# Pacing of the modulation-vector work through the layer-0 convolution loop

A Trainium2 kernel in Tile, reviewed for correctness before it was run.

## The reference

~~~python
import jax, jax.numpy as jnp
from jax import lax
import numpy as np
D_MODEL = 1024
BATCH = 1
SEQ = 1024
DEPTH = 2
GRID_W = 64
CTX_LEN = 256
N_MIXERS = 2
D_FF = 4 * D_MODEL
CONV_W = 3
ML_HEADS = 8
ML_DV = D_MODEL // ML_HEADS
ML_DQK = ML_DV // 2
ML_QK_COLS = 2 * ML_HEADS * ML_DQK
ML_QKV_COLS = ML_QK_COLS + ML_HEADS * ML_DV
ML_PROJ_COLS = ML_QKV_COLS + ML_HEADS * ML_DV
ML_CHUNK = 128
EPS = 1e-6
N_CONV_LAYERS = (DEPTH + N_MIXERS - 1) // N_MIXERS
N_MLSTM_LAYERS = DEPTH // N_MIXERS
kernel_name = 'hybrid_shortconv_mlstm_dit'
def _rmsnorm(x, w):
    x32 = x.astype(jnp.float32)
    y = x32 * lax.rsqrt(jnp.mean(x32 * x32, axis=-1, keepdims=True) + EPS)
    return y.astype(x.dtype) * w
def _modulate(h, shift, scale):
    return h * (1 + scale) + shift
def _dwconv_centred(u, w, axis):
    n = u.shape[axis]
    half = CONV_W // 2
    pad = [(0, 0)] * u.ndim
    pad[axis] = (half, CONV_W - 1 - half)
    up = jnp.pad(u, pad)
    out = w[0] * lax.slice_in_dim(up, 0, n, axis=axis)
    for j in range(1, CONV_W):
        out = out + w[j] * lax.slice_in_dim(up, j, j + n, axis=axis)
    return out
def _short_conv_mixer(h, w_in, conv_w, w_out, rows):
    bsz, t_len, d = h.shape
    b_gate, c_gate, u = jnp.split(h @ w_in, 3, axis=-1)
    u = c_gate * u
    if rows is None:
        y = _dwconv_centred(u, conv_w, axis=1)
    else:
        y = _dwconv_centred(u.reshape(bsz, rows, GRID_W, d), conv_w, axis=2).reshape(bsz, t_len, d)
    return (b_gate * y) @ w_out
def _sqrelu_mlp(h, w1, w2):
    return jnp.square(jax.nn.relu(h @ w1)) @ w2
def _mlstm_inputs(h, w_qkvo, w_if, b_if, with_o):
    bsz, t_len, _ = h.shape
    p = h @ (w_qkvo if with_o else w_qkvo[:, :ML_QKV_COLS])
    q = p[..., :ML_HEADS * ML_DQK]
    k = p[..., ML_HEADS * ML_DQK:ML_QK_COLS]
    v = p[..., ML_QK_COLS:ML_QKV_COLS]
    o = p[..., ML_QKV_COLS:] if with_o else None
    def heads(a, dh):
        return a.reshape(bsz, t_len, ML_HEADS, dh).transpose(0, 2, 1, 3).astype(jnp.float32)
    q = heads(q, ML_DQK) * (ML_DQK ** -0.5)
    k = heads(k, ML_DQK)
    v = heads(v, ML_DV)
    g = (jnp.einsum('btd,rdg->rbgt', h, w_if) + b_if[:, None, :, None]).astype(jnp.float32)
    ig = g[:, :, :ML_HEADS]
    lf = jax.nn.log_sigmoid(g[:, :, ML_HEADS:])
    return q, k, v, o, ig, lf
def _mlstm_scan(q, k, v, ig, lf, state, with_output):
    bsz, nh, t_len, _ = q.shape
    dv = v.shape[-1]
    nc = t_len // ML_CHUNK
    def chunks(a):
        a = a.reshape(a.shape[:2] + (nc, ML_CHUNK) + a.shape[3:])
        return jnp.moveaxis(a, 2, 0)
    xs = (chunks(q), chunks(k), chunks(v), chunks(ig), chunks(lf))
    tri = jnp.tril(jnp.ones((ML_CHUNK, ML_CHUNK), dtype=bool))
    def body(carry, inp):
        c_mat, n_vec, m = carry
        qc, kc, vc, ic, fc = inp
        b = jnp.cumsum(fc, axis=-1)
        out = None
        if with_output:
            logd = b[..., :, None] - b[..., None, :] + ic[..., None, :]
            logd = jnp.where(tri, logd, -jnp.inf)
            inter = b + m[..., None]
            m_t = jnp.maximum(inter, jnp.max(logd, axis=-1))
            s = jnp.einsum('bhtd,bhsd->bhts', qc, kc) * jnp.exp(logd - m_t[..., None])
            w_inter = jnp.exp(inter - m_t)
            num = jnp.einsum('bhts,bhsv->bhtv', s, vc) + w_inter[..., None] * jnp.einsum('bhtd,bhdv->bhtv', qc, c_mat)
            den = jnp.sum(s, axis=-1) + w_inter * jnp.einsum('bhtd,bhd->bht', qc, n_vec)
            out = num / jnp.maximum(jnp.abs(den), jnp.exp(-m_t))[..., None]
        b_last = b[..., -1]
        dec = b_last[..., None] - b + ic
        m_new = jnp.maximum(b_last + m, jnp.max(dec, axis=-1))
        wk = jnp.exp(dec - m_new[..., None])
        a = jnp.exp(b_last + m - m_new)
        c_new = a[..., None, None] * c_mat + jnp.einsum('bhsd,bhsv->bhdv', kc * wk[..., None], vc)
        n_new = a[..., None] * n_vec + jnp.einsum('bhs,bhsd->bhd', wk, kc)
        return (c_new, n_new, m_new), out
    state, hs = lax.scan(body, state, xs)
    if with_output:
        hs = jnp.moveaxis(hs, 0, 2).reshape(bsz, nh, t_len, dv)
    return hs, state
def _mlstm_readout(h, o, norm_w, w_out):
    bsz, nh, t_len, dv = h.shape
    h = h.transpose(0, 2, 1, 3)
    h = h * lax.rsqrt(jnp.mean(h * h, axis=-1, keepdims=True) + EPS)
    h = h.reshape(bsz, t_len, nh * dv).astype(o.dtype) * norm_w
    return (jax.nn.sigmoid(o) * h) @ w_out
def _mlstm_mixer(hx, hc, w_qkvo, w_if, b_if, norm_w, w_out, ctx_out):
    qx, kx, vx, ox, igx, lfx = _mlstm_inputs(hx, w_qkvo, w_if, b_if, True)
    qc, kc, vc, oc, igc, lfc = _mlstm_inputs(hc, w_qkvo, w_if, b_if, ctx_out)
    bsz = hx.shape[0]
    zero = (jnp.zeros((bsz, ML_HEADS, ML_DQK, ML_DV), jnp.float32),
            jnp.zeros((bsz, ML_HEADS, ML_DQK), jnp.float32),
            jnp.zeros((bsz, ML_HEADS), jnp.float32))
    hx_sum = 0.0
    hc_sum = 0.0
    for r in range(2):
        if r == 0:
            flip = lambda a: a
        else:
            flip = lambda a: jnp.flip(a, axis=2)
        hc_r, st = _mlstm_scan(flip(qc), flip(kc), flip(vc), flip(igc[r]), flip(lfc[r]), zero, ctx_out)
        hx_r, _ = _mlstm_scan(flip(qx), flip(kx), flip(vx), flip(igx[r]), flip(lfx[r]), st, True)
        hx_sum = hx_sum + flip(hx_r)
        if ctx_out:
            hc_sum = hc_sum + flip(hc_r)
    yx = _mlstm_readout(hx_sum, ox, norm_w, w_out)
    yc = _mlstm_readout(hc_sum, oc, norm_w, w_out) if ctx_out else None
    return yx, yc
def setup_inputs(seed: int = 0) -> dict:
    key = jax.random.key(seed)
    ks = jax.random.split(key, 20)
    f32 = jnp.float32
    def nrm(k, shape, fan_in):
        return jax.random.normal(k, shape, f32) * (fan_in ** -0.5)
    x = jax.random.normal(ks[0], (BATCH, SEQ, D_MODEL), f32)
    c = jax.random.normal(ks[1], (BATCH, D_MODEL), f32)
    ctx = jax.random.normal(ks[2], (BATCH, CTX_LEN, D_MODEL), f32)
    c_ctx = jax.random.normal(ks[3], (D_MODEL,), f32)
    norm_w = 1.0 + 0.02 * jax.random.normal(ks[4], (DEPTH, 4, D_MODEL), f32)
    mod_w = nrm(ks[5], (DEPTH, D_MODEL, 6 * D_MODEL), D_MODEL)
    mod_b = 0.01 * jax.random.normal(ks[6], (DEPTH, 6 * D_MODEL), f32)
    mlp_w1 = nrm(ks[7], (DEPTH, D_MODEL, D_FF), D_MODEL)
    mlp_w2 = nrm(ks[8], (DEPTH, D_FF, D_MODEL), D_FF)
    conv_w_in = nrm(ks[9], (N_CONV_LAYERS, D_MODEL, 3 * D_MODEL), D_MODEL)
    conv_w = nrm(ks[10], (N_CONV_LAYERS, CONV_W, D_MODEL), CONV_W)
    conv_w_out = nrm(ks[11], (N_CONV_LAYERS, D_MODEL, D_MODEL), D_MODEL)
    ml_w_qkvo = nrm(ks[12], (N_MLSTM_LAYERS, D_MODEL, ML_PROJ_COLS), D_MODEL)
    ml_w_if = nrm(ks[13], (N_MLSTM_LAYERS, 2, D_MODEL, 2 * ML_HEADS), D_MODEL)
    ig_b = 0.1 * jax.random.normal(ks[14], (N_MLSTM_LAYERS, 2, ML_HEADS), f32)
    fg_b = jnp.linspace(3.0, 6.0, ML_HEADS, dtype=f32) + 0.1 * jax.random.normal(ks[15], (N_MLSTM_LAYERS, 2, ML_HEADS), f32)
    ml_b_if = jnp.concatenate([ig_b, fg_b], axis=-1)
    ml_norm_w = 1.0 + 0.02 * jax.random.normal(ks[16], (N_MLSTM_LAYERS, ML_HEADS * ML_DV), f32)
    ml_w_out = nrm(ks[17], (N_MLSTM_LAYERS, ML_HEADS * ML_DV, D_MODEL), ML_HEADS * ML_DV)
    return {'x': x, 'c': c, 'ctx': ctx, 'c_ctx': c_ctx, 'norm_w': norm_w, 'mod_w': mod_w, 'mod_b': mod_b,
            'mlp_w1': mlp_w1, 'mlp_w2': mlp_w2, 'conv_w_in': conv_w_in, 'conv_w': conv_w,
            'conv_w_out': conv_w_out, 'ml_w_qkvo': ml_w_qkvo, 'ml_w_if': ml_w_if, 'ml_b_if': ml_b_if,
            'ml_norm_w': ml_norm_w, 'ml_w_out': ml_w_out}
def reference(x, c, ctx, c_ctx, norm_w, mod_w, mod_b, mlp_w1, mlp_w2, conv_w_in, conv_w, conv_w_out,
              ml_w_qkvo, ml_w_if, ml_b_if, ml_norm_w, ml_w_out):
    rows = x.shape[1] // GRID_W
    silu_c = jax.nn.silu(c)[:, None, :]
    silu_cc = jax.nn.silu(c_ctx)
    cx = ctx
    for i in range(DEPTH):
        last = i == DEPTH - 1
        kind = i % N_MIXERS
        j = i // N_MIXERS
        nw = norm_w[i]
        mx = jnp.split(silu_c @ mod_w[i] + mod_b[i], 6, axis=-1)
        hx = _modulate(_rmsnorm(x, nw[0]), mx[0], mx[1])
        need_ctx = (not last) or kind == 1
        if need_ctx:
            mc = jnp.split(silu_cc @ mod_w[i] + mod_b[i], 6, axis=-1)
            hc = _modulate(_rmsnorm(cx, nw[0]), mc[0], mc[1])
        if kind == 0:
            yx = _short_conv_mixer(hx, conv_w_in[j], conv_w[j], conv_w_out[j], rows)
            yc = _short_conv_mixer(hc, conv_w_in[j], conv_w[j], conv_w_out[j], None) if not last else None
        else:
            yx, yc = _mlstm_mixer(hx, hc, ml_w_qkvo[j], ml_w_if[j], ml_b_if[j], ml_norm_w[j], ml_w_out[j],
                                  not last)
        x = x + mx[2] * _rmsnorm(yx, nw[1])
        x = x + mx[5] * _rmsnorm(_sqrelu_mlp(_modulate(_rmsnorm(x, nw[2]), mx[3], mx[4]), mlp_w1[i], mlp_w2[i]), nw[3])
        if not last:
            cx = cx + mc[2] * _rmsnorm(yc, nw[1])
            cx = cx + mc[5] * _rmsnorm(_sqrelu_mlp(_modulate(_rmsnorm(cx, nw[2]), mc[3], mc[4]), mlp_w1[i], mlp_w2[i]), nw[3])
    return x
_drawn_inputs = setup_inputs
def setup_inputs(seed=0):
    import zlib
    import numpy as np
    out = dict(_drawn_inputs(seed))
    spreads = {}
    factors = {}
    for name, (base, spread) in spreads.items():
        noise = np.random.default_rng([zlib.crc32(name.encode()), seed]).standard_normal(out[name].shape)
        drawn = base * np.exp(spread * noise) if base else spread * noise
        out[name] = __import__('jax').numpy.asarray(drawn.astype(out[name].dtype))
    for name, factor in factors.items():
        out[name] = (out[name] * factor).astype(out[name].dtype)
    return out
~~~

## The kernel before

This version read memory that it had not written, or went out of bounds:

~~~text
RuntimeError: Attempt to read data for sbuf tensor AB_69 (id: 10) accessed memory that's uninitialized
~~~

Parts that the change does not touch are left out, as marked.

~~~python
from contextlib import ExitStack
import concourse.bass as bass
import concourse.tile as tile
from concourse import mybir
from concourse.masks import make_identity
from concourse._compat import with_exitstack
F32 = mybir.dt.float32
F32R = mybir.dt.float32r
AF = mybir.ActivationFunctionType
ALU = mybir.AluOpType
PSUM = bass.MemoryType.PSUM
P = 128
D = 1024
KD = D // P
CTX = 256
SEQ = 1024
TOK = CTX + SEQ
NT = TOK // P
NCT = CTX // P
DFF = 4096
EPS = 1e-6
HEADS = 8
PASSES = ((0, 0), (0, 1), (1, 0))
C_NORM = 0
C_MODB = 64
C_CONV = 160
C_MLN = 184
C_C = 192
C_GB = 208
N_COLS = 209
# ... lines 31 to 50 left out
):
    nc = tc.nc
    pool = lambda name, **kw: tc.tile_pool(name=name, reuse_waits="tile", **kw)
    cpool = ctx.enter_context(pool("const", bufs=1))
    ident = cpool.tile([P, P], F32, name="ident")
    make_identity(nc, ident)
    cols = cpool.tile([P, N_COLS], F32, name="cols")
    nc.sync.dma_start(cols, cols_in)
    sel = cpool.tile([4, 2], F32, name="sel")
    nc.vector.tensor_add(sel, ident[0:4, 0:4:2], ident[0:4, 1:4:2])
    mhalf = cpool.tile([P, 8], F32, name="mhalf")
    nc.gpsimd.memset(mhalf, -0.5)
    AB = cpool.tile([P, 2, 2, 2, 2, 8], F32, name="AB")
    hold = {}
    def new_hT(es):
        hold["hT"] = es.enter_context(pool("hT", bufs=1, side="right")).tile([P, KD, 2, TOK], F32R, name="hT")
# ... lines 67 to 80 left out
    NA = 8
# ... lines 82 to 85 left out
    def slot(shape):
        pl, i = ring["slots"][ring["n"] % len(ring["slots"])]
        ring["n"] += 1
        return pl.tile(shape, F32R, tag=f"w{i}", name=f"w{i}")
# ... lines 90 to 94 left out
    def load_w(src, rp=rawp):
        n = src.shape[-1]
        raw = rp.tile([P, 1024], F32, tag="raw", name="raw")[:, 0:n]
# ... lines 98 to 104 left out
    def mm_feat(ps, w, t0, n):
        for k in range(KD):
            for i, (a, b) in enumerate(PASSES):
                nc.tensor.matmul(
                    ps,
                    w[a][:, k * P : (k + 1) * P],
                    hold["hT"][:, k, b, t0 : t0 + n],
                    start=(k == 0 and i == 0),
                    stop=(k == KD - 1 and i == 2),
                )
    sig = small.tile([P, 16], F32, tag="sig", name="sig", bufs=1)
    nc.scalar.activation(sig, cols[:, C_C : C_C + 16], AF.Sigmoid)
    sil = cpool.tile([P, 16], F32, name="sil")
    nc.vector.tensor_mul(sil, sig, cols[:, C_C : C_C + 16])
    c4 = cpool.tile([P, KD, 4], F32R, name="c4")
    sil4 = cpool.tile([P, KD, 4], F32, name="sil4")
    nc.gpsimd.memset(sil4, 0.0)
    DIRECT = (0, 1, 2, 3)
# ... lines 123 to 127 left out
    def mod_cols(l, p, src, nv, tp):
# ... lines 129 to 136 left out
        cc = small.tile([P, 2, 8], F32, tag="cc", name="cc", bufs=2)
# ... lines 138 to 141 left out
        g = small.tile([P, 2, 8], F32, tag="cc", name="g", bufs=2)
        nc.vector.tensor_mul(g[:, 0:nv], cc[:, 0:nv], nw)
        pt = tp.tile([P, 512], F32, tag="tp", name="pg")
        nc.tensor.transpose(pt[0 : 8 * nv, 0:P], g[:, 0:nv].rearrange("p v k -> p (v k)"), ident)
        gr = small.tile([16, P], F32, tag="gr", name="gr", bufs=1)
        nc.scalar.copy(gr[0 : 8 * nv], pt[0 : 8 * nv, 0:P])
        nc.sync.dma_start(gate_d[l, n, 0:nv].rearrange("v (k c) -> (v k) c", c=P), gr[0 : 8 * nv])
    def mod_chunk(kk, tp, P0, rps):
        srcs = [mod0[kk, :, h * 1024 : (h + 1) * 1024] for h in range(2)]
        ps = tp.tile([P, 512], F32, tag="tp", name="mod")
        if kk in DIRECT:
            ws = [rps[h].tile([P, 1024], F32, tag="raw", name="raw") for h in range(2)]
            for h in range(2):
                nc.sync.dma_start(ws[h], srcs[h])
            parts = [(sil4[:, k, :], ws[k // 4]) for k in range(KD)]
        else:
            ws = [load_w(srcs[h], rps[h]) for h in range(2)]
            parts = [(c4[:, k, :], ws[k // 4][a]) for k in range(KD) for a in range(2)]
        for i, (cc, w) in enumerate(parts):
            k = i * KD // len(parts)
            nc.tensor.matmul(
                ps[0:4, 0:256],
                cc,
                w[:, (k % 4) * 256 : (k % 4 + 1) * 256],
                start=(i == 0),
                stop=(i == len(parts) - 1),
            )
        row = P0.tile([4, 256], F32, tag="row", name="row")
# ... lines 170 to 177 left out
        cc = small.tile([P, 2], F32, tag="cc0", name="cc0", bufs=2)
        nc.vector.tensor_add(cc, ps[:, 258:260], mb(1))
        nc.vector.scalar_tensor_tensor(AB[:, 0, 0, 0, :, kk], cc, 1.0, nw, ALU.add, ALU.mult)
    def mod_dve(l, p, tp, MD):
        nv = 2 if l == 0 or p < 2 else 1
        ac = [MD.tile([P, D], F32, tag=f"macc{v}", name="macc") for v in range(nv)]
        def rows(k):
            raw = MD.tile([P, D], F32, tag="mraw", name="mraw", bufs=2)
            nc.sync.dma_start(raw, mod_w[l, k * P : (k + 1) * P, p * D : (p + 1) * D])
            for v in range(nv):
                s = sil[:, v * 8 + k : v * 8 + k + 1]
                if k == 0:
                    nc.vector.tensor_scalar(ac[v], raw, s, None, ALU.mult)
                else:
                    nc.vector.scalar_tensor_tensor(ac[v], raw, s, ac[v], ALU.mult, ALU.add)
        mc = small.tile([P, 2, 8], F32, tag="mc", name="mc", bufs=2)
        def column(v):
            for h in range(2):
                pt = tp.tile([P, 512], F32, tag="tp", name="pm")
# ... lines 197 to 205 left out
    def rstd_of(ss, n, scale=1.0 / D):
        r = small.tile([P, 8], F32, tag="rstd", name="rstd", bufs=8)
# ... lines 208 to 210 left out
    def unit(xt, xn, jk):
        ss = small.tile([P, 1], F32, tag="ss", name="ss")
# ... lines 213 to 215 left out
    def pre_norm(xts, xns, junk, t, l, n, T, tp):
        for xt, xn, jk in zip(xts, xns, junk):
            unit(xt, xn, jk)
        nt = len(xts)
        W = nt * P
        per = 512 // W
        v = 1 if t < NCT else 0
        T0 = t * P
        def rest(tp=tp, tag="tp"):
            for k0 in range(0, KD, per):
                pt = tp.tile([P, 512], F32, tag=tag, name="pt")
                val = T.tile([P, per, W], F32, tag="val", name="val")
# ... lines 228 to 243 left out
    def post_norm(ys, xsrc, G, T, tt):
        xt = T.tile([P, D], F32, tag="xt", name="xt")
        nc.sync.dma_start(xt, xsrc)
        ss = small.tile([P, 2], F32, tag="ss2", name="ss2")
        for h in range(2):
            nc.scalar.activation(tt[:, h * 512 : (h + 1) * 512], ys[h], AF.Square, accum_out=ss[:, h : h + 1])
        s1 = small.tile([P, 1], F32, tag="ss", name="s1")
# ... lines 251 to 257 left out
    class Gates:
        def __init__(self, T, l, n):
            self.T, self.l, self.n, self.v = T, l, n, None
        def __call__(self, t):
            v = 1 if t < NCT else 0
            if v != self.v:
                self.v = v
                self.G = self.T.tile([P, D], F32, tag="G", name="G", bufs=1)
                nc.sync.dma_start(self.G, gate_d[self.l, self.n, v].partition_broadcast(P))
            return self.G
    PIECE = {1: 0, 2: 1, 4: 2, 5: 3, 6: 4, 7: 5, 3: 6}
# ... lines 269 to 273 left out
    def pre_norm2(xns, t, l, tp):
        v = 1 if t < NCT else 0
        def rest(A, c0, pl, tag, m):
            for k0 in range(0, 4, m):
                val, S = [pl.tile([P, 4, m, P], F32, tag=tag, name=nm, bufs=4 if l and m == 1 else 3) for nm in ("val2", "S2")]
                for kk in range(m):
                    pt = tp.tile([P, 512], F32, tag="tp", name="pt2")
# ... lines 281 to 285 left out
                    for j in range(2):
                        k = k0 + kk + 4 * j
                        nc.scalar.activation(
                            val[:, 1:3, kk] if j else val[:, 0::3, kk],
                            pt[:, j * 256 : (j + 1) * 256].rearrange("p (i c) -> p i c", c=P),
                            AF.Identity,
# ... lines 292 to 300 left out
    def out_proj(l, zsrc, held, wsrc, tiles, xsrc, xdst, T, X, Z, acc, tp, G, A, early):
        ws = [load_w(wsrc[k * P : (k + 1) * P, :]) for k in range(KD)]
        later, xns, left = None, [], []
        for t in tiles:
            zs = Z.tile([P, 2, KD, P], F32R, tag="zs", name="zs")
            last = held(t)
            nz = KD - len(last)
            zt = (Z if l else rawp).tile([P, nz * P if l else 1024], F32, tag="zt" if l else "raw", name="zt")
            zt = zt[:, 0 : nz * P].rearrange("p (k c) -> p k c", c=P)
# ... lines 310 to 314 left out
            ps = [acc.tile([P, 512], F32, tag="acc", name=f"op{h}") for h in range(2)]
            for k in range(KD):
                for h in range(2):
                    for i, (a, b) in enumerate(PASSES):
                        nc.tensor.matmul(
                            ps[h],
                            zs[:, a, k, :],
                            ws[k][b][:, h * 512 : (h + 1) * 512],
                            start=(k == 0 and i == 0),
                            stop=(k == KD - 1 and i == 2),
                        )
            if later is not None:
                later()
            tt = X.tile([P, D], F32, tag="xn", name="tt", bufs=4)
# ... lines 329 to 331 left out
            ss = small.tile([P, 1], F32, tag="ss", name="ss")
# ... lines 333 to 335 left out
            xns.append(tt)
            if len(xns) == 2:
                i = (t - tiles[0]) // 2
                rest = pre_norm2(xns, t - 1, l, tp)
                xns = []
                if i < early:
                    later = lambda rest=rest, i=i: rest(A, i * P, T, "xt", 2)
                else:
                    left.append(lambda A, rest=rest, i=i: rest(A, (i - early) * P, X, "vs", 1))
        return left
    NQ = DFF // P // 2
    def up_weights(l, q, M=None):
        raw = []
        for j in range(2):
            r = rawp.tile([P, 1024], F32, tag="raw", name="raw")
# ... lines 351 to 353 left out
        if M is None:
            tw = rawp.tile([P, 1024], F32, tag="raw", name="tw0")
            t2, t3 = tw[:, 0:512], tw[:, 512:1024]
        else:
            t2, t3 = [M.tile([P, 512], F32, tag="tw", name="tw", bufs=2) for _ in range(2)]
# ... lines 359 to 370 left out
    def up_group(l, q, w, A, n, c0, pl, acc):
        def prod(ps, i, first):
            for k in range(4):
                for j, (a, b) in enumerate(PASSES):
                    nc.tensor.matmul(
                        ps,
                        w[i][:, a, k * P : (k + 1) * P],
                        A[:, PIECE[i], b, k, :],
                        start=(first and k == 0 and j == 0),
                        stop=(k == 3 and j == 2),
                        skip_group_check=not first,
                    )
        bank = lambda nm: acc.tile([P, 512], F32, tag="acc", name=nm)[:, 0:n]
        st = pl.tile([P, 7, n], F32, tag="st7", name="st7", bufs=1)
        r11, r12, r22, c21, u2 = [st[:, i] for i in (0, 1, 2, 5, 6)]
        X, Y, Z, W = bank("psX"), bank("psY"), bank("psZ"), bank("psW")
# ... lines 387 to 410 left out
    def down_sums(l, k, M):
        r = []
        for j in range(2):
            r.append(M.tile([P, 1024], F32, tag=f"rw{j}", name="rw", bufs=1))
            nc.sync.dma_start(r[j], w2[l, (2 * k + j) * P : (2 * k + j + 1) * P, :])
        (b11, b12), (b21, b22) = [(x[:, 0:512], x[:, 512:1024]) for x in r]
        t3 = M.tile([P, 512], F32, tag="tw", name="t3", bufs=2)
# ... lines 418 to 425 left out
    def mlp_up(l, As, sX, left, S1, acc):
# ... lines 427 to 434 left out
        with pool("M", bufs=1, side="right") as M:
# ... lines 436 to 439 left out
            for q in range(2, NQ):
                w = up_weights(l, q, M)
                for _ in range(2 if q in (6, 10) else 1):
                    down_sums(l, sums_due, M)
                    sums_due += 1
                both = [(A0, n0, 0, S1), (A1, n1, n0, M)]
                for A, n, c0, pl in both if q < NQ - 1 else both[::-1]:
                    up_group(l, q, w, A, n, c0, pl, acc)
    def mlp_down(l, pairs, xsrc, finish, T, H, Y, acc, G, side=()):
        NP = len(pairs)
        quarter = lambda nm: Y.tile([P, NP, 512], F32, name=nm)
        p1, u2, u4, c22 = quarter("p1"), quarter("u2"), quarter("u4"), quarter("c22")
        def w_piece(i, k):
            row = lambda j: w2[l, (2 * k + j) * P : (2 * k + j + 1) * P, :]
            src = {1: row(0)[:, 0:512], 2: row(1)[:, 0:512], 3: row(1)[:, 512:1024]}
            r = rawp.tile([P, 1024], F32, tag="raw", name="raw2")[:, 0:512]
            nc.sync.dma_start(r, src[i] if i in src else t_d[l, k, :, {4: 0, 6: 1, 5: 2, 7: 3}[i]])
            return piece(r)
        def h_piece(src, shape):
            n = shape[0] * (shape[1] if len(shape) > 1 else 1)
            r = H.tile([P, NP * P], F32, tag="hr", name="hr", bufs=3)[:, 0:n]
            h = H.tile([P, 2, NP * P], F32R, tag="hp", name="hp", bufs=4)[:, :, 0:n]
            dst = r if len(shape) == 1 else r.rearrange("p (k c) -> p k c", c=P)
            nc.sync.dma_start(dst, src)
            nc.scalar.copy(h[:, 0], r)
            nc.vector.tensor_sub(h[:, 1], r, h[:, 0].bitcast(F32))
            return h
        def mm(ps, h, o, w, first, last):
            for j, (a, b) in enumerate(PASSES):
                nc.tensor.matmul(
                    ps, h[:, a, o : o + P], w[:, b], start=(first and j == 0), stop=(last and j == 2)
                )
        add = nc.vector.tensor_add
        def evict(i, p, ps):
# ... lines 474 to 485 left out
            elif i == 2:
                add(p1[:, p], ps, p1[:, p])
            else:
                add(u4[:, p], ps, u4[:, p])
                todo.append(lambda: done(pairs[p][0], [p1[:, p], u4[:, p]]))
        def done(t, ys):
            tt = T.tile([P, D], F32, tag="tmp", name="tt")
            xt = post_norm(ys, xsrc(t), G(t), T, tt)
            nxt = finish(t, xt, tt)
            if nxt is not None:
                rests.append(nxt)
        def step():
            if rests:
                rests.pop(0)()
            elif todo:
                todo.pop(0)()
        todo, rests = list(side), []
        for i in (1, 6, 5, 7, 4, 2, 3):
            ps = [acc.tile([P, 512], F32, tag="acc", name="psd") for _ in pairs]
            full = NQ // 2 if i == 3 else NQ
            for k in range(full):
                w = w_piece(i, k)
                h = h_piece(hid_d[l, PIECE[i], k, :, 0 : NP * P], [NP * P])
                for p in range(NP):
                    mm(ps[p], h, p * P, w, k == 0, k == NQ - 1)
                if k % 3 != 2:
                    step()
            if full < NQ:
                ws = [w_piece(i, k) for k in range(full, NQ)]
                for p in range(NP):
                    for k0 in range(full, NQ, 4):
                        src = hid_d[l, PIECE[i], k0 : k0 + 4, :, p * P : (p + 1) * P].rearrange("k p n -> p k n")
                        h = h_piece(src, [4, P])
                        for k in range(k0, k0 + 4):
                            mm(ps[p], h, (k - k0) * P, ws[k - full], False, k == NQ - 1)
                    evict(i, p, ps[p])
                    if p:
                        step()
                        step()
            else:
                for p in range(NP):
                    evict(i, p, ps[p])
        while todo:
            todo.pop(0)()
        return rests
    def tok(a):
        return lambda t: a[t * P : (t + 1) * P, :]
    def src0(t):
        return cx[t * P : (t + 1) * P, :] if t < NCT else x[(t - NCT) * P : (t - NCT + 1) * P, :]
    GROUPS = ((0, 256), (256, 512), (768, 512))
    all_tiles = list(range(NT))
    x_tiles = all_tiles[NCT:]
    sT = ExitStack()
    new_hT(sT)
    T = sT.enter_context(pool("T0", bufs=2, side="right"))
    with ExitStack() as s0:
        sB = ExitStack()
        ringB = sB.enter_context(pool("ringB", bufs=1))
        set_ring(ringB, 8)
        zlast = sB.enter_context(pool("zlast", bufs=1)).tile([P, TOK], F32, name="zlast")
        sC = ExitStack()
        C = sC.enter_context(pool("conv", bufs=2))
        def conv_c(psc, n):
            c = C.tile([P, 512], F32, tag="c", name="c")
            nc.scalar.copy(c[:, 0:n], psc[:, 0:n])
            return c
        def conv_y(psu, c, m, t0, n):
            cw = [cols[:, C_CONV + j * 8 + m : C_CONV + j * 8 + m + 1] for j in range(3)]
            u = C.tile([P, 512], F32, tag="u", name="u", bufs=1)
            nc.vector.tensor_mul(u[:, 0:n], psu[:, 0:n], c[:, 0:n])
            y = C.tile([P, 512], F32, tag="y", name="y")
            row = CTX if t0 == 0 else 64
            ur = u[:, 0:n].rearrange("p (r w) -> p r w", w=row)
            yr = y[:, 0:n].rearrange("p (r w) -> p r w", w=row)
            nc.scalar.activation(y[:, 0:n], u[:, 0:n], AF.Identity, scale=cw[1])
            nc.vector.scalar_tensor_tensor(
                yr[:, :, 1:row], ur[:, :, 0 : row - 1], cw[0], yr[:, :, 1:row], ALU.mult, ALU.add
            )
            nc.vector.scalar_tensor_tensor(
                yr[:, :, 0 : row - 1], ur[:, :, 1:row], cw[2], yr[:, :, 0 : row - 1], ALU.mult, ALU.add
            )
            return y
        def conv_z(psb, y, m, t0, n):
            z = zlast[:, t0 : t0 + n] if m == KD - 1 else C.tile([P, 512], F32, tag="z", name="z")[:, 0:n]
            nc.vector.tensor_mul(z, psb[:, 0:n], y[:, 0:n])
            if m < KD - 1:
                nc.sync.dma_start(zd[m, :, t0 : t0 + n], z)
        def conv_mm(w, t0, n, name):
            ps = acc.tile([P, 512], F32, tag="acc", name=name)
            mm_feat(ps[:, 0:n], w, t0, n)
            return ps
        with pool("P0", bufs=2) as P0:
            junk = P0.tile([P, D], mybir.dt.bfloat16, tag="junk", name="junk", bufs=1)
            xt0 = []
            def fetch(tiles):
                for t in tiles:
                    tag, bufs = (("xt", 2), ("xt", 2), ("tmp", 3), ("tmp", 3), ("tmp", 3), ("G", 1))[t % 6]
                    xt = T.tile([P, D], F32, tag=tag, name="xt0", bufs=bufs)
                    nc.sync.dma_start(xt, src0(t))
                    xt0.append(xt)
            def modulated(kk):
                pt = tp.tile([P, 512], F32, tag="tp", name="pt0")
                for t in range(4):
                    nc.tensor.transpose(pt[:, t * P : (t + 1) * P], xt0[t][:, kk * P : (kk + 1) * P], ident)
                val = T.tile([P, 512], F32, tag="val", name="val0")
                for v, sl in ((1, slice(0, CTX)), (0, slice(CTX, 512))):
                    nc.scalar.activation(
                        val[:, sl],
                        pt[:, sl],
                        AF.Identity,
                        scale=AB[:, 0, 0, 0, v, kk : kk + 1],
                        bias=AB[:, 0, 0, 1, v, kk : kk + 1],
                    )
                hT = hold["hT"]
                nc.vector.tensor_copy(hT[:, kk, 0, 0:512], val)
                nc.vector.tensor_sub(hT[:, kk, 1, 0:512], val, hT[:, kk, 0, 0:512].bitcast(F32))
            ws = []
            ps0 = [[acc.tile([P, 512], F32, tag="acc", name=f"ps0{g}{i}") for i in range(3)] for g in range(2)]
            def conv_k(k):
                for g in range(2):
                    for j in range(3):
                        for i, (a, b) in enumerate(PASSES):
                            nc.tensor.matmul(
                                ps0[g][j][:, 0:256],
                                ws[j][a][:, k * P : (k + 1) * P],
                                hold["hT"][:, k, b, g * 256 : (g + 1) * 256],
                                start=(k == 0 and i == 0),
                                stop=(k == KD - 1 and i == 2),
                            )
            slots = ring["slots"]
            for kk in range(KD):
                ring["slots"] = slots[6:]
                mod_chunk(kk, tp, P0, (rawp, P0))
                if kk < 2:
                    fetch((2 * kk, 2 * kk + 1))
                elif kk < 5:
                    ring["slots"], n = slots[0:6], ring["n"]
                    ring["n"] = 2 * (kk - 2)
                    ws.append(load_w(cin[(1, 2, 0)[kk - 2] * KD]))
                    ring["n"] = n
                elif kk == 5:
                    fetch((4, 5))
                if kk == 1:
                    for t in range(4):
                        unit(xt0[t], xt0[t], junk)
                if kk > 1:
                    if kk == 2:
                        modulated(0)
                        modulated(1)
                    modulated(kk)
                if kk == 5:
                    for k in range(kk):
                        conv_k(k)
                if kk > 5:
                    conv_k(kk - 1)
            ring["slots"], ring["n"] = slots, 6
            conv_k(KD - 1)
            for g in range(2):
                c = conv_c(ps0[g][0], 256)
                y = conv_y(ps0[g][1], c, 0, g * 256, 256)
                conv_z(ps0[g][2], y, 0, g * 256, 256)
            for t in range(4, NT, 2):
                if t > 4:
                    fetch((t, t + 1))
                pre_norm(xt0[t : t + 2], xt0[t : t + 2], [junk, junk], t, 0, 0, T, tp)()
                c = conv_c(conv_mm(ws[0], t * P, 256, "psc"), 256)
                y = conv_y(conv_mm(ws[1], t * P, 256, "psu"), c, 0, t * P, 256)
                conv_z(conv_mm(ws[2], t * P, 256, "psb"), y, 0, t * P, 256)
        with pool("MD", bufs=1) as MD:
            mods = [(0, 2), (1, 2), (0, 3), (1, 3), (0, 4), (1, 4), (0, 5), (1, 0), (1, 1)]
            state = {"slot": 0, "due": 2, "done": []}
            def tick():
                if state["slot"] >= state["due"]:
                    if state["done"]:
                        state["done"].pop(0)()
                    if mods and not state["done"]:
                        state["due"] += 4 if mods[0][0] == 1 and mods[0][1] > 1 else 8
                        rows, state["done"] = mod_dve(*mods.pop(0), tp, MD)
                        for f in rows:
                            f()
                state["slot"] += 1
            for m in range(1, KD):
                ws = [load_w(cin[part * KD + m]) for part in (1, 2, 0)]
                for t0, n in GROUPS:
                    c = conv_c(conv_mm(ws[0], t0, n, "psc"), n)
                    tick()
                    y = conv_y(conv_mm(ws[1], t0, n, "psu"), c, m, t0, n)
                    tick()
                    conv_z(conv_mm(ws[2], t0, n, "psb"), y, m, t0, n)
                    tick()
        sT.close()
        sC.close()
        sA = ExitStack()
        A0 = sA.enter_context(pool("A0", bufs=1, side="right")).tile([P, 7, 2, 4, 384], F32R, name="A0")
        sX, sT = ExitStack(), ExitStack()
        X = sX.enter_context(pool("X", bufs=2, side="right"))
        T = sT.enter_context(pool("T", bufs=3, side="right"))
        with pool("Z", bufs=2) as Z:
            left = out_proj(
                0, lambda t: zd[0 : KD - 1, :, t * P : (t + 1) * P].rearrange("k p t -> p k t"),
                lambda t: [zlast[:, t * P : (t + 1) * P]], cout,
                all_tiles, src0, tok(xd[0]), T, X, Z, acc, tp, Gates(T, 0, 0), A0, 3,
            )
        sB.close()
        sT.close()
        set_ring()
        with pool("S1", bufs=1) as S1, pool("A1", bufs=1) as pA1:
            A1 = pA1.tile([P, 7, 2, 4, 256], F32R, name="A1")
            mlp_up(0, ((A0, 384), (A1, 256)), sX, left, S1, acc)
        sA.close()
    sH, sT = ExitStack(), ExitStack()
    new_hT(sH)
    T = sT.enter_context(pool("T1", bufs=2, side="right"))
    with pool("Y", bufs=1) as Y, pool("H", bufs=1) as H:
        def finish(t, xt, tt):
            if t >= NCT:
                nc.sync.dma_start(tok(xd[1])(t), xt)
            return pre_norm([xt], [tt], [tt], t, 1, 0, T, tp)
        pend = mlp_down(
            0, [(t, t + 1) for t in range(0, NT, 2)], tok(xd[0]), finish, T, H, Y, acc, Gates(T, 0, 1)
        )
    set_ring(None, 0, 4)
    PG = ((0, 256), (256, 384), (640, 384), (1024, 256))
    R = 40
    HP = 1500
    f0, f1 = slice(0, 8), slice(32, 40)
    ch = lambda t: t.rearrange("r (c s) -> r c s", s=P)
    sG = ExitStack()
    sgp = sG.enter_context(pool("sg", bufs=2))
    with ExitStack() as s1:
        K1 = s1.enter_context(pool("K1", bufs=1))
        pr = s1.enter_context(pool("pair", bufs=2))
        acol = K1.tile([P, 8, 2, 8], F32, name="acol")
        wkcol = K1.tile([P, NT, 2, 8], F32, name="wkcol")
        flcol = K1.tile([P, 8, 2, 8], F32, name="flcol")
        adb = K1.tile([P, HEADS, NT], F32, name="adb")
        mask = K1.tile([P, 2, P], F32, name="mask")
        lower, upper = slice(0, 64), slice(64, P)
        qz = K1.tile([P, 2, SEQ], F32, name="qz")
        nc.gpsimd.memset(qz[upper, 0], 0.0)
        nc.gpsimd.memset(qz[lower, 1], 0.0)
        nc.gpsimd.memset(mask, 0.0)
        NEG = -1e30
        nc.gpsimd.affine_select(mask[:, 0], mask[:, 0], pattern=[[1, P]], compare_op=ALU.is_ge, fill=NEG, base=0, channel_multiplier=-1)
        nc.gpsimd.affine_select(mask[:, 1], mask[:, 1], pattern=[[-1, P]], compare_op=ALU.is_ge, fill=NEG, base=0, channel_multiplier=1)
        zall = pr.tile([P, TOK], F32, tag="V", name="zall")
        gcol = pr.tile([P, NT, 4, 32], F32, tag="kT", name="gcol")
        nc.gpsimd.memset(gcol, 0.0)
        GP = 288
        def gate_rows():
            for i in range(0, NT, 4):
                n = min(4, NT - i)
                pt = acc.tile([P, 512], F32, tag="acc", name="ptz")
                for t in range(i, i + n):
                    nc.tensor.transpose(
                        pt[:, (t - i) * P : (t - i + 1) * P], gcol[:, t].rearrange("p g c -> p (g c)"), ident
                    )
                nc.scalar.activation(
                    zall[:, i * P : (i + n) * P], pt[:, 0 : n * P], AF.Identity, bias=cols[:, C_GB : C_GB + 1]
                )
        class Pair:
            def __init__(self, j):
                self.j = j
                self.kT = pr.tile([P, TOK], F32, tag="kT", name="kT")
                self.V = pr.tile([P, NT, 2, 129], F32, tag="V", name="V")
                nc.gpsimd.memset(self.V[:, :, :, 128:129], 1.0)
                self.g, self.per = (GP, 3) if j == 0 else (256, 4)
                with tc.high_priority(offset=HP if j == 0 else 0):
                    self.w = load_w(wk[j])
                    n = self.per * self.g
                    src = wvg if j == 0 else wv[j - 1]
                    self.wv = [load_w(src[:, i : min(i + n, KD * self.g)]) for i in range(0, KD * self.g, n)]
            def k(self, groups, ps_pool=tp, tag="tp"):
                for t0, n in groups:
                    ps = ps_pool.tile([P, 512], F32, tag=tag, name="psk")
                    mm_feat(ps[:, 0:n], self.w, t0, n)
                    nc.scalar.copy(self.kT[:, t0 : t0 + n], ps[:, 0:n])
            def v(self, tiles):
                for t in tiles:
                    ps = tp.tile([P, 512], F32, tag="tp", name="psv")
                    for k in range(KD):
                        for i, (a_, b_) in enumerate(PASSES):
                            nc.tensor.matmul(
                                ps[:, 0 : self.g],
                                hold["hT"][:, k, a_, t * P : (t + 1) * P],
                                self.wv[k // self.per][b_][:, k % self.per * self.g : (k % self.per + 1) * self.g],
                                start=(k == 0 and i == 0),
                                stop=(k == KD - 1 and i == 2),
                            )
                    nc.scalar.copy(self.V[:, t, :, 0:128], ps[:, 0:256].rearrange("p (h v) -> p h v", h=2))
                    if self.g > 256:
                        nc.scalar.copy(gcol[:, t, :, 0:8], ps[:, 256:GP].rearrange("p (g c) -> p g c", g=4))
            def q(self, groups):
                w = load_w(wq[self.j])
                for t0, n in groups:
                    ps = tp.tile([P, 512], F32, tag="tp", name="psq")
                    mm_feat(ps[:, 0:n], w, t0, n)
                    for hh, r in enumerate((lower, upper)):
                        nc.scalar.activation(
                            qz[r, hh, t0 - CTX : t0 - CTX + n], ps[r, 0:n], AF.Identity, scale=0.125
                        )
        XG = ((256, 512), (768, 512))
        pair = Pair(0)
        pair.k(PG[0:2], acc, "acc")
        pair.v([0, 1, 2, 3, 4, 5, 7, 9])
        for f in pend:
            f(acc, "acc")
        pair.v([6, 8])
        gate_rows()
        pair.k(PG[2:])
        sT.close()
        with pool("gates", bufs=1, side="right") as gp:
            lf = gp.tile([R, TOK], F32, name="lf")
            nc.sync.dma_start(lf, zall[64 : 64 + R])
            l1 = gp.tile([R, TOK], F32, name="l1")
            nc.scalar.activation(l1, lf, AF.Abs)
            nc.scalar.activation(l1, l1, AF.Exp, scale=-1.0)
            nc.scalar.activation(l1, l1, AF.Ln, bias=1.0)
            nc.vector.scalar_tensor_tensor(lf, lf, 0.0, l1, ALU.min, ALU.subtract)
            msk = gp.tile([R, TOK], F32, name="msk")
            nc.gpsimd.memset(msk, 1.0)
            nc.gpsimd.memset(msk[0:8, 0::P], 0.0)
            nc.gpsimd.memset(msk[32:40, P - 1 :: P], 0.0)
            b = gp.tile([R, TOK], F32, name="b")
            m = gp.tile([R, TOK], F32, name="m")
            nc.gpsimd.memset(b, 0.0)
            nc.gpsimd.memset(m, 0.0)
            nc.vector.tensor_tensor_scan(b[f0], msk[f0], lf[f0], 0.0, ALU.mult, ALU.add)
            nc.vector.tensor_tensor_scan(b[f1, ::-1], msk[f1, ::-1], lf[f1, ::-1], 0.0, ALU.mult, ALU.add)
            nc.vector.tensor_tensor_scan(m[f0], lf[f0], zall[f0], 0.0, ALU.add, ALU.max)
            nc.vector.tensor_tensor_scan(
                m[f1, 0:CTX][:, ::-1], lf[f1, 0:CTX][:, ::-1], zall[f1, 0:CTX][:, ::-1], 0.0, ALU.add, ALU.max
            )
            nc.vector.tensor_tensor_scan(
                m[f1, CTX:][:, ::-1], lf[f1, CTX:][:, ::-1], zall[f1, CTX:][:, ::-1], m[f1, 0:1], ALU.add, ALU.max
            )
            a = gp.tile([R, TOK], F32, name="a")
            nc.vector.tensor_sub(a, zall[0:R], b)
            M_ = gp.tile([R, TOK], F32, name="M_")
            nc.vector.tensor_sub(M_, m, b)
            ml = gp.tile([R, NT], F32, name="ml")
            mp = gp.tile([R, NT], F32, name="mp")
            ad = gp.tile([R, NT], F32, name="ad")
            adst = gp.tile([R, NT], F32, name="adst")
            nc.gpsimd.memset(ml, 0.0)
            nc.gpsimd.memset(mp, 0.0)
            nc.vector.tensor_copy(ml[f0], M_[f0, P - 1 :: P])
# ... lines 833 to 860 left out
            for src, dst, c0 in ((wkr, wkcol, 0), (a, acol, NCT), (m, flcol, NCT)):
                pt = acc.tile([P, 512], F32, tag="acc", name="ptg")
# ... lines 863 to 870 left out
        sts = [hp.tile([P, NT, 2, 129], F32, name=f"st{i}", bufs=1) for i in range(2)]
# ... lines 872 to 874 left out
        def states(pair):
            j = pair.j
            for c in range(NT):
                pk = acc.tile([P, 512], F32, tag="acc", name="pk")
                nc.tensor.transpose(pk[:, 0:P], pair.kT[:, c * P : (c + 1) * P], ident)
                kk = hp.tile([P, 2, 2, 64], F32, tag="kk", name="kk")
                for hh in range(2):
# ... lines 882 to 885 left out
                    )
                sb = 1 - c if c < NCT else NT + 1 - c
                for hh in range(2):
                    o = 128 + hh * 129
# ... lines 890 to 901 left out
        def attend(pair, hh):
            h = 2 * pair.j + hh
            kT, V, st = pair.kT, pair.V, sts[hh]
            qw = hp.tile([P, SEQ], F32, tag="qw", name="qw")
# ... lines 906 to 908 left out
            if pair.j < HEADS // 2 - 1:
                hb = hp.tile([P, 8, P], F32, tag="hb", name="hb")
            else:
                hb = pr.tile([P, 8, P], F32, tag="V" if hh else "kT", name="hb")
            ssq = small.tile([P, 8], F32, tag="ssq", name="ssq", bufs=4)
            Dm = {}
            def front(c):
                if c % 2 == 0:
                    D2 = hp.tile([P, 2, 2 * P], F32, tag="Dm", name="Dm")
# ... lines 918 to 926 left out
                po = acc.tile([P, 512], F32, tag="acc", name="po")
# ... lines 928 to 931 left out
                pm = hp.tile([P, 2, P], F32, tag="pm", name="pm")
                nc.vector.tensor_mul(pm, po[:, 0:P].unsqueeze(1).broadcast_to([P, 2, P]), Dc)
                return po, pm
            def back(c, po, pm):
# ... lines 936 to 943 left out
                dn = small.tile([P, 2], F32, tag="dn", name="dn")
# ... lines 945 to 947 left out
                h1 = hp.tile([P, P], F32, tag="h1", name="h1")
# ... lines 949 to 957 left out
            def out_gate():
# ... lines 959 to 964 left out
                sg = sgp.tile([P, SEQ], F32, tag="sg", name="sg")
                for t0, n in XG:
                    ps = tp.tile([P, 512], F32, tag="tp", name="pso")
# ... lines 968 to 970 left out
            def read_out(sg):
                for i in range(2):
                    pt = acc.tile([P, 512], F32, tag="acc", name="pth")
# ... lines 974 to 983 left out
        for j in range(HEADS // 2):
            if j:
                pair = nxt if j == 1 else Pair(j)
                if j > 1:
                    pair.k(GROUPS)
# ... lines 989 to 1004 left out
    A0 = sA.enter_context(pool("A2", bufs=1, side="right")).tile([P, 7, 2, 4, 256], F32R, name="A2")
    X = sX.enter_context(pool("X2", bufs=2, side="right"))
    T = sT.enter_context(pool("T2", bufs=3, side="right"))
# ... lines 1008 to 1017 left out
    with pool("S3", bufs=1) as S1, pool("A3", bufs=1) as pA1:
        A1 = pA1.tile([P, 7, 2, 4, 256], F32R, name="A3")
        mlp_up(1, ((A0, 256), (A1, 256)), sX, left, S1, acc)
    sA.close()
    with ExitStack() as s2:
        MD = s2.enter_context(pool("MD2", bufs=1, side="right"))
        T = s2.enter_context(pool("T3", bufs=2, side="right"))
        Y = s2.enter_context(pool("Y2", bufs=1))
        H = s2.enter_context(pool("H2", bufs=1))
# ... lines 1027 to 1078 left out
def kernel(**inputs):
# ... lines 1080 to 1086 left out
    for name, a in lay_out(inputs).items():
        a = _np.ascontiguousarray(a)
        arrays[f"in_{name}_dram"] = a
        args[name] = nc.dram_tensor(f"in_{name}_dram", a.shape, _mybir.dt.from_np(a.dtype), kind="ExternalInput").ap()
    out = nc.dram_tensor("out_0_dram", (SEQ, D), F32, kind="ExternalOutput").ap()
# ... lines 1092 to 1096 left out
~~~

## The change

Most of the modulation vectors of both layers are built on VectorE in the gaps of the layer-0 short-convolution matmuls, one job from `mods` at a time, paced by `tick()` and `state["due"]`. The change sets the budget of a two-vector job to `7 + len(mods) % 2` ticks instead of 8, and leaves one-vector jobs at 4. The whole list, including the jobs for layer 1's first norm, then completes inside the convolution loop, with VectorE work still spread almost evenly over it.

~~~diff
--- before.py
+++ after.py
@@ -658,9 +658,9 @@
                 if state["slot"] >= state["due"]:
                     if state["done"]:
                         state["done"].pop(0)()
                     if mods and not state["done"]:
-                        state["due"] += 4 if mods[0][0] == 1 and mods[0][1] > 1 else 8
+                        state["due"] += 4 if mods[0][0] == 1 and mods[0][1] > 1 else 7 + len(mods) % 2
                         rows, state["done"] = mod_dve(*mods.pop(0), tp, MD)
                         for f in rows:
                             f()
                 state["slot"] += 1
~~~

## The check

The check is the build for the chip, then a run in the instruction-level simulator with its race detector on. The run must end, and the outputs must be finite and agree with the reference within bounds. The ways it can end:

A. it passes
B. a data race: two accesses to the same memory (SBUF, PSUM or DRAM) that nothing orders, a PSUM bank conflict among them
C. a semaphore race: a wait that different increments can meet, or an increment or clear that is not ordered with a wait and can change what the wait sees
D. deadlock or hang: instructions wait on each other for ever, whether the build finds the cycle, the simulator stops, or the run times out
E. NaN or inf turns up in an output or on the way
F. wrong values: finite, but they differ from the reference by more than the check allows
G. a read of memory that was never written or still holds another tile's data, or an access out of bounds
H. the build refuses the kernel: no space, an operand or instruction that the hardware rules do not allow, or a check of the builder such as low-precision accumulation
I. the chip stops the program with an error

## The review, before the run

**What the earlier failure says.** `AB` has no initial fill, so each slice that is read must be written by a modulation job. Layer 0's first norm is written in `mod_chunk`. The other slices come from `mod_dve` jobs started by `tick()`. No drain of `state["done"]` follows the `for m in range(1, KD)` loop, so a closure not popped by the last tick never enters the program. The first question is therefore a count.

**Tick supply.** There are 7 values of `m`, 3 entries in `GROUPS` and 3 calls of `tick()` per group. That is 63 ticks, slots 0 to 62.

**Old schedule.** `due` starts at 2 and the increments are 8, 4, 8, 4, 8, 4, 8, 8, 8, so the last `due` is 62. One closure of job (1, 1) is popped at slot 62 and any further one is lost. Job (1, 1) makes a scale slice for layer 1, which the `pre_norm` in `finish` reads. This matches the reported read of `AB`, and shows that a two-vector job has at least two closures.

**New schedule.** `len(mods)` is evaluated before `mods.pop(0)`, so it counts the job being started. The two-vector jobs see these lengths:
- (0, 2) sees 9, (0, 3) sees 7, (0, 4) sees 5 and (0, 5) sees 3. Each gets 8.
- (1, 0) sees 2 and gets 7.
- (1, 1) sees 1 and gets 8.

Only one budget changes. The `due` values become 2, 10, 14, 22, 26, 34, 38, 46, 53, 61. Job (1, 1) is popped at slots 61 and 62, so exactly two closures fit, with no spare tick.

**Least trusted place.** The return of `mod_dve` is not shown. `column(v)` loops over both halves itself, which suggests one closure per vector, with `mod_cols` called at the end of the last one. That gives two closures for (1, 1), and both run. If `mod_cols` is a separate third closure, it falls at slot 63, which does not exist, and `AB` stays unwritten exactly as before. The budgets of 4 and 8 follow `nv` = 1 and 2, which fits closures counted per vector. A cut that frees precisely one tick also fits a shortage of one.

**Order of jobs.** A job starts only under `if mods and not state["done"]`. With two closures, (1, 0) is popped at 53 and 54, and (1, 1) starts at 54. The rows of (1, 1) rewrite `macc0` and `macc1`, which have one buffer each, after the columns of (1, 0) that read them have been issued. Tile orders that reuse.

**`mraw`, `mc`, `cc`, PSUM tag `tp`.** Allocation order is the same as before, with the tail moved one tick earlier and one closure added at the end. No tile is held across a job in a new way, so no new slot cycle appears. In this loop the convolution matmuls use `acc`, not `tp`.

**End of pool `MD`.** The last closure is issued at slot 62, inside the `with` block, so its accumulators are still live.

**Readers of earlier jobs.** (0, 3) and (0, 4) finish by slot 35 and feed the layer-0 `out_proj`. The gate rows of (0, 2), (1, 2) and (0, 5) finish by slot 47. (1, 3) and (1, 4) finish by slot 38. Job (1, 5) is absent from `mods`; `MD2` is opened in the last stage, presumably for it, and the change does not reach it.

**PSUM and races.** No access pattern, matmul flag or DMA changes. The Trainium skill page "PSUM — Partial Sum Buffer" warns about two engines in one bank and quadrant; the tiles here keep their banks, and Tile orders the accesses.

**Numerics and build.** The same operations run in the same order within each job. No shape, dtype or pool size moves. The mLSTM stage and the second MLP ran after the old failure point, so this version's run says nothing about them, but the change does not touch them.

Chances: A 0.69, B 0.01, C 0.01, D 0.02, E 0.01, F 0.02, G 0.22, H 0.01, I 0.01.

Forecast: A

## The result

The version passed the check. It also gave the right result on a Trainium2 chip.

## Why

The change moves one budget, and a count over the printed code shows what that does. `tick()` is called three times per group, there are three entries in `GROUPS`, and `for m in range(1, KD)` makes seven trips. That gives 63 calls, with `state["slot"]` running from 0 to 62 when tested.

Each job's closures are popped one per tick by `state["done"].pop(0)()`, and only once `slot >= due`. The printed loop is followed by `sT.close()` with no drain. A closure still in `state["done"]` after slot 62 therefore never enters the program.

Before the change the increments to `due` were 8, 4, 8, 4, 8, 4, 8, 8, 8 from a start of 2, ending at 62. Job (1, 1) got one pop. That version stopped on an uninitialised read of `AB`.

After the change `len(mods)` is read before `mods.pop(0)`. The two-vector jobs see 9, 7, 5, 3, 2 and 1. Only (1, 0), which sees 2, gets 7 instead of 8. The last `due` is 61, so job (1, 1) is popped at slots 61 and 62.

The two runs together fix the number of closures, if the `AB` error came from this lost tail. With one closure per two-vector job the old schedule would have lost nothing. With three, the new schedule would still drop the last. A failure before and a pass after leave exactly two for job (1, 1), provided that what its last closure writes is read later. The body of `column` and the return of `mod_dve` are in lines left out, so the split of work between the two closures is not shown.

There is no slack. An initial `"due": 3`, or one more two-vector job in `mods`, would again push a closure past slot 62. The first would lose the same closure of (1, 1) as before; what the second would lose depends on where the job stands in the list. Neither was run.

Starting a job one tick after `due`, behind a second closure, does not disturb this count. `due` accumulates from its own old value, not from the slot at which the job starts. Job (1, 0) is popped at 53 and 54, job (1, 1) starts at 54, and its `due` is still 61.

The accumulators `macc0` and `macc1` have one buffer each, since `MD` is opened with `bufs=1`. The line `if mods and not state["done"]` lets the next job start only after the last column closure of the previous one has been issued. Tile then orders the new first write after those reads. Without that test, a new job would overwrite `state["done"]` while closures reading the old tiles were still unissued, and those closures would be lost.

Both closures of (1, 1) are issued inside `with pool("MD", bufs=1) as MD`, so the accumulators are still allocated. The likely reader, `pre_norm([xt], [tt], [tt], t, 1, 0, T, tp)` in `finish`, whose use of `AB` is in lines left out, comes much later in code order. Tile's tracking orders it after the writes to `AB`.

The numerics keep the same operations within each job. The result confirms them end to end, including the mLSTM stage and the second MLP.

The evidence does not settle which elements of `AB` the old run read, because the message names only the tensor. It also does not settle whether the shorter budget costs or saves time.

## On a chip

The Trainium skill page "PSUM — Partial Sum Buffer" says that data and written-bits persist in PSUM from one kernel to the next. The reported right result on a Trainium2 chip answers the question for that run only, and nothing shown gives its inputs or the number of runs.

## The review in hindsight

The forecast was right, and the deciding step was the tick count: "Job (1, 1) is popped at slots 61 and 62, so exactly two closures fit, with no spare tick." It rested on reading `len(mods)` before the pop and on noticing that nothing drains `state["done"]` after the loop. The remaining doubt, a third closure for `mod_cols`, could not be closed from the lines printed; the pass closes it.

Two statements are loose. The review says that the old error "shows that a two-vector job has at least two closures". The message names only `AB`, so this was a strong inference rather than a proof. The sentence that the later stages "ran after the old failure point, so this version's run says nothing about them" is muddled: it is the earlier version's run that gives no evidence there, while this version's run covers them.

## What to carry to other kernels

When work is paced out through a loop by a counter, count the calls the loop supplies and the calls the work list needs, down to the last deferred closure. Look for a drain after the loop; without one, a surplus of a single closure silently drops its writes, and the fault can appear later in another stage, here as an uninitialised read in the simulator. When a budget depends on the length of a list, check whether the length is read before or after the pop. A schedule that fits with no spare call should be counted again after any change to the list, the start value or the loop bounds.
